# A change to a kernel

A Trainium2 kernel in Tile. Each change is traced through the code before it is run; then its result is given, and at the end why.

## The inputs

From the reference program:

~~~python
D_MODEL = 1024
BATCH = 1
SEQ = 1024
DEPTH = 2
HEAD_DIM = 64
BLOCK = 128
DIFF_HEADS = 6
DIFF_QK_DIM = HEAD_DIM // 2
DIFF_V_DIM = HEAD_DIM
DIFF_WIDTH = DIFF_HEADS * DIFF_V_DIM
GMLP_GROUPS = 4
GMLP_GROUP_DIM = 64
GMLP_WIDTH = GMLP_GROUPS * GMLP_GROUP_DIM
CHUNK = 128
SWA_HEADS = 6
SWA_KV_HEADS = 2
SWA_GROUP = SWA_HEADS // SWA_KV_HEADS
SWA_WIDTH = SWA_HEADS * HEAD_DIM
WINDOW = 128
MIX_WIDTH = DIFF_WIDTH + GMLP_WIDTH + SWA_WIDTH
IN_SIZES = (DIFF_HEADS * 2 * DIFF_QK_DIM, DIFF_HEADS * 2 * DIFF_QK_DIM, DIFF_WIDTH,
            GMLP_WIDTH, GMLP_WIDTH,
            SWA_WIDTH, SWA_KV_HEADS * HEAD_DIM, SWA_KV_HEADS * HEAD_DIM)
IN_WIDTH = 384 + 384 + 384 + 256 + 256 + 384 + 128 + 128
D_FF = ((-(-8 * D_MODEL // 3) + 255) // 256) * 256
PLE_DIM = 256
N_ATTN_HEADS = DIFF_HEADS + SWA_HEADS
ALIBI_MAX_EXP = 8.0
EPS = 1e-6
NEG_INF = -1e30
kernel_name = 'hybrid_parallel_group_encoder_block'
_drawn_inputs = setup_inputs
def setup_inputs(seed: int = 0) -> dict:
    key = jax.random.key(seed)
    ks = jax.random.split(key, 24)
    def nrm(k, shape, scale):
        return jax.random.normal(k, shape, jnp.float32) * scale
    def gain(k, shape):
        return 1.0 + 0.05 * jax.random.normal(k, shape, jnp.float32)
    L = DEPTH
    return {
        'x': nrm(ks[0], (BATCH, SEQ, D_MODEL), 1.0),
        'p': nrm(ks[1], (DEPTH, BATCH, SEQ, PLE_DIM), 1.0),
        'g_pre_mix': gain(ks[2], (L, D_MODEL)),
        'w_in': nrm(ks[3], (L, D_MODEL, IN_WIDTH), D_MODEL ** -0.5),
        'lam_q1': nrm(ks[4], (L, DIFF_QK_DIM), 0.1),
        'lam_k1': nrm(ks[5], (L, DIFF_QK_DIM), 0.1),
        'lam_q2': nrm(ks[6], (L, DIFF_QK_DIM), 0.1),
        'lam_k2': nrm(ks[7], (L, DIFF_QK_DIM), 0.1),
        'g_diff_sub': gain(ks[8], (L, DIFF_V_DIM)),
        'gmlp_ln_g': gain(ks[9], (L, GMLP_WIDTH)),
        'gmlp_ln_b': nrm(ks[10], (L, GMLP_WIDTH), 0.02),
        'w_spatial': nrm(ks[11], (L, GMLP_GROUPS, CHUNK, CHUNK), CHUNK ** -0.5),
        'b_spatial': gain(ks[12], (L, GMLP_GROUPS, CHUNK)),
        'swa_sinks': nrm(ks[13], (L, SWA_HEADS), 0.5),
        'w_out': nrm(ks[14], (L, MIX_WIDTH, D_MODEL), MIX_WIDTH ** -0.5),
        'g_post_mix': gain(ks[15], (L, D_MODEL)),
        'g_pre_ffn': gain(ks[16], (L, D_MODEL)),
        'w_ffn_in': nrm(ks[17], (L, D_MODEL, 2 * D_FF), D_MODEL ** -0.5),
        'w_ffn_out': nrm(ks[18], (L, D_FF, D_MODEL), D_FF ** -0.5),
        'g_post_ffn': gain(ks[19], (L, D_MODEL)),
        'w_ple_up': nrm(ks[20], (L, PLE_DIM, D_MODEL), PLE_DIM ** -0.5),
        'w_ple_gate': nrm(ks[21], (L, D_MODEL, D_MODEL), D_MODEL ** -0.5),
        'g_ple_gate': gain(ks[22], (L, D_MODEL)),
        'g_ple_post': gain(ks[23], (L, D_MODEL)),
    }
def setup_inputs(seed=0):
    import zlib
    import numpy as np
    out = dict(_drawn_inputs(seed))
    spreads = {}
    factors = {'lam_q2': 7.857, 'gmlp_ln_b': 5.204, 'swa_sinks': 5.932, 'g_ple_gate': 4.39}
    for name, (base, spread) in spreads.items():
        noise = np.random.default_rng([zlib.crc32(name.encode()), seed]).standard_normal(out[name].shape)
        drawn = base * np.exp(spread * noise) if base else spread * noise
        out[name] = __import__('jax').numpy.asarray(drawn.astype(out[name].dtype))
    for name, factor in factors.items():
        out[name] = (out[name] * factor).astype(out[name].dtype)
    return out
~~~

## The kernel

This version passes the check below. Parts that the changes do not touch are left out, as marked.

~~~python
import math
from contextlib import ExitStack
import numpy as np
import concourse.bass as bass
import concourse.tile as tile
from concourse import mybir
from concourse.masks import make_identity
from concourse._compat import with_exitstack
F32 = mybir.dt.float32
F32R = mybir.dt.float32r
F16 = mybir.dt.float16
BF16 = mybir.dt.bfloat16
# ... lines 13 to 15 left out
AX = mybir.AxisListType
P = 128
DM = 1024
S = 1024
NT = S // P
KT = DM // P
DEPTH = 2
HD = 64
DH = 6
SH = 6
GROUPS = 4
DFF = 2816
ND = DFF // P
PLE = 256
EPS = 1e-6
BIG = 1e32
HUGE = 3.0e38
C_AQ, C_AK, C_AV, C_BU, C_BV, C_CQ, C_CK, C_CV = 0, 384, 768, 1152, 1408, 1664, 2048, 2176
SLOPES = [float(np.exp2(np.float32(-8.0) * np.float32(k) / np.float32(12.0))) for k in range(1, 13)]
SWA_SLOPES, DIFF_SLOPES = SLOPES[:SH], SLOPES[SH:]
SCORE_BANKS = (0, 2)
PROJ_BANKS = (5, 6, 7)
AV_BANKS = (6, 7)
PT_BANKS = (4, 5)
FILL = "q03RrQ21"
FILL_FIRST = 5
STACK_AT = {11: (2,), 20: (3, 4, 5)}
WIDE_P = set(range(2, 28, 3)) | set(range(28, 38))
# ... lines 44 to 50 stand in the diff
    tc: tile.TileContext,
    x, p, g_pre_mix, w_in, lam_q1, lam_k1, lam_q2, lam_k2, g_diff_sub,
    gmlp_ln_g, gmlp_ln_b, w_spatial, b_spatial, swa_sinks, w_out, g_post_mix,
    g_pre_ffn, w_ffn_in, w_ffn_out, g_post_ffn, w_ple_up, w_ple_gate,
    g_ple_gate, g_ple_post, out,
):
    nc = tc.nc
    sb = ctx.enter_context(tc.tile_pool(name="sb", bufs=1))
    psp = ctx.enter_context(tc.tile_pool(name="ps", bufs=1, space=bass.MemoryType.PSUM))
    drp = ctx.enter_context(tc.tile_pool(name="dr", bufs=1, space=bass.MemoryType.DRAM))
    uid = [0]
    def nm(s):
        uid[0] += 1
        return f"{s}_{uid[0]}"
    def new(tag, shape, dt=F32):
        return sb.tile(shape, dt, tag=tag, name=nm(tag), bufs=BUFS[tag])
    def stat(k):
        if spos[0] + k > 256:
            spos[0] = 0
        spos[0] += k
        return stats[:, spos[0] - k : spos[0]]
    banks = psp.tile([P, 8, 512], F32, name="banks")
    stamp, held = list(range(8)), set()
    def pick(starts, width, hold):
        ok = [i for i in starts if not held & set(range(i, i + width))]
        i = min(ok, key=lambda j: max(stamp[j : j + width]))
        for j in range(i, i + width):
            stamp[j] = max(stamp) + 1
            if hold:
                held.add(j)
        return i
    def pbank2(hold=False):
        i = pick(SCORE_BANKS, 2, hold)
        return banks[:, i : i + 2]
    def pbank(among=range(4, 8), hold=False):
        i = pick(among, 1, hold)
        b = banks[:, i]
        bank_of[id(b)] = (i, b)
        return b
    bank_of = {}
    def pfree(b):
# ... lines 92 to 99 stand in the diff
    make_identity(nc, ident)
    neghalf = sb.tile([P, 8], F32, name="neghalf")
    nc.vector.memset(neghalf, -0.5)
    dist = sb.tile([P, 1920], F16, name="dist")
    wtab = sb.tile([P, 384], BF16, name="wtab")
    qscale = sb.tile([P, 8], F32, name="qscale")
    for j in range(3):
        for g in range(2):
            rows = slice(64 * g, 64 * g + 64)
            nc.vector.memset(qscale[rows, j : j + 1], -(32.0 ** -0.5) / DIFF_SLOPES[2 * j + g])
            nc.vector.memset(qscale[rows, 4 + j : 5 + j], -(64.0 ** -0.5) / SWA_SLOPES[j + 3 * g])
# ... lines 111 to 116 stand in the diff
    def split(hi, lo, src, eng):
        nc.scalar.activation(hi, src, AF.Copy)
        eng.tensor_tensor(lo, src, hi.bitcast(F32), op=ALU.subtract)
    def pair(tag):
        if tag in "WF":
# ... lines 122 to 139 stand in the diff
        r = stat(k)
        nc.gpsimd.tensor_tensor(r, v, neghalf[:, :k], op=ALU.pow)
        return r
    def norm(dst, src, junk, g):
        ss = stat(1)
# ... lines 145 to 182 stand in the diff
        for hf in range(2):
            pr = new(tags[hf], [P, 4, PLE])
            nc.sync.dma_start(pr, p[l, 0, hf * 512 : (hf + 1) * 512, :].rearrange("(t p) c -> p t c", p=P))
            for k in range(2):
                pp = pbank()
                for t in range(4):
                    nc.tensor.transpose(pp[:, t * P : (t + 1) * P], pr[:, t, k * P : (k + 1) * P], ident)
                hi = pT[k][0][:, hf * 512 : (hf + 1) * 512]
# ... lines 191 to 197 stand in the diff
        for hf in range(2):
            pe = pbank()
            for k in range(2):
                for a, b in ((0, 0), (0, 1), (1, 0)):
                    nc.tensor.matmul(pe, pT[k][a][:, t * P : (t + 1) * P], wup[k][b][:, hf * 512 : (hf + 1) * 512],
                                     start=(k == 0 and a == 0 and b == 0), stop=(k == 1 and a == 1))
            nc.scalar.activation(ev[:, hf], pe, AF.Copy)
        nc.sync.dma_start(e_d[l][t], ev)
    def load_wb(l, k):
        win = w_in[l]
        rows = slice(k * P, (k + 1) * P)
        return unit("W" if k < 6 else "F", lambda r: [
# ... lines 210 to 222 stand in the diff
        ti = new("P", [P, 1024], I32)
        nc.gpsimd.iota(ti[:, :960], pattern=[[-1, 960]], base=896 - 960 * c, channel_multiplier=1)
        nc.scalar.activation(dist[:, 960 * c : 960 * c + 960], ti[:, :960], AF.Abs)
    tw = new("P", [P, 1024])
    nc.vector.tensor_copy(tw[:, :384], dist[:, 768:1152])
    nc.gpsimd.affine_select(out=tw[:, :384], in_=tw[:, :384], pattern=[[-1, 384]], compare_op=ALU.is_ge,
                            fill=BIG, base=256, channel_multiplier=1)
    nc.gpsimd.affine_select(out=tw[:, :384], in_=tw[:, :384], pattern=[[1, 384]], compare_op=ALU.is_ge,
                            fill=BIG, base=0, channel_multiplier=-1)
    nc.vector.tensor_copy(wtab, tw[:, :384])
    for l in range(DEPTH):
        lam_init = 0.8 - 0.6 * math.exp(-0.3 * l)
        win = w_in[l]
        lay = sb.tile([P, 288], F32, tag="lay", name=nm("lay"), bufs=BUFS["lay"])
        gsub = lay[:, 0:64]
        sinks, nsink = lay[:, 64:70], lay[:, 72:78]
        bsp = lay[:, 80:84]
        nlam = lay[:, 84:85]
        lams = lay[:, 96:224].rearrange("p (a b) -> p a b", b=32)
        nc.sync.dma_start(gsub, g_diff_sub[l : l + 1, :].to_broadcast([P, 64]))
        nc.sync.dma_start(sinks, swa_sinks[l : l + 1, :].to_broadcast([P, 6]))
        nc.sync.dma_start(bsp, b_spatial[l].rearrange("g t -> t g"))
        for i, a in enumerate((lam_q1, lam_q2, lam_k1, lam_k2)):
            nc.sync.dma_start(lams[:, i], a[l : l + 1, :].to_broadcast([P, 32]))
        nc.vector.tensor_scalar(gsub, gsub, 1.0 - lam_init, None, op0=ALU.mult)
        nc.vector.tensor_scalar(nsink, sinks, -1.0, None, op0=ALU.mult)
        lp, le = lay[:, 224:288].rearrange("p (a b) -> p a b", b=32), lay[:, 88:90]
        nc.vector.tensor_tensor(lp, lams[:, 0:2], lams[:, 2:4], op=ALU.mult)
        nc.vector.tensor_reduce(le, lp, axis=AX.X, op=ALU.add)
        nc.scalar.activation(le, le, AF.Exp)
        nc.vector.tensor_tensor(nlam, le[:, 1:2], le[:, 0:1], op=ALU.subtract)
        nc.vector.tensor_scalar(nlam, nlam, -lam_init, None, op0=ALU.add)
        mixp = new("P", [P, 1024])
        wsT, lng, lnb = mixp[:, 0:512], mixp[:, 512:768], mixp[:, 768:1024]
        wsr = new("raw", [P, 1024])
        nc.sync.dma_start(wsr[:, :512].rearrange("t (g s) -> t g s", s=P), w_spatial[l].rearrange("g t s -> t g s"))
        nc.sync.dma_start(lng, gmlp_ln_g[l : l + 1, :].to_broadcast([P, 256]))
        nc.sync.dma_start(lnb, gmlp_ln_b[l : l + 1, :].to_broadcast([P, 256]))
        pw = pbank()
        for g in range(GROUPS):
            nc.tensor.transpose(pw[:, g * P : (g + 1) * P], wsr[:, g * P : (g + 1) * P], ident)
        nc.scalar.activation(wsT, pw, AF.Copy)
# ... lines 265 to 288 stand in the diff
                ps = pbank(PROJ_BANKS)
                cols_mm(ps, w, hf)
                st = new("G", [P, 2, 512], F32R)
                hi, lo = st[:, 0], st[:, 1]
                if qk == 0:
                    sc = qscale[:, j : j + 1]
                    nc.scalar.activation(hi, ps, AF.Copy, scale=sc)
                    nc.vector.scalar_tensor_tensor(lo, ps, sc, hi.bitcast(F32), op0=ALU.mult, op1=ALU.subtract)
                else:
                    nc.scalar.activation(hi, ps, AF.Copy)
                    nc.vector.tensor_tensor(lo, ps, hi.bitcast(F32), op=ALU.subtract)
# ... lines 300 to 306 stand in the diff
                def pieces(r):
                    rv = r.rearrange("p (k c) -> p k c", c=P)
                    return [(rv[:, :, 64 * g : 64 * g + 64],
                             win[:, C_CQ + 64 * (b + 3 * g) : C_CQ + 64 * (b + 3 * g) + 64]
                             .rearrange("(k p) c -> p k c", p=P)) for g in range(2)]
                w = unit("F", pieces, nc.vector)
            else:
                w = cols_unit("F", win, C_CK)
            for hf in range(2):
# ... lines 316 to 322 stand in the diff
                    if hf == 0:
                        ck.append(new("W", [P, 2, S])[:, 0])
                    nc.scalar.activation(ck[0][:, hf * 512 : (hf + 1) * 512], ps, AF.Copy)
                yield
        def swa(t, b):
            k0, k1 = max(0, t - 1), min(NT, t + 2)
            nk = k1 - k0
            off = (k0 - t + 1) * P
            n = nk * P
            nmx, ssum = stat(2), stat(2)
            pr = new("G", [P, 2, 512])
            sc2 = pbank2()
            for g in range(2):
                h = b + 3 * g
                sc = sc2[:, g]
                rows = slice(64 * g, 64 * g + 64)
                nc.tensor.matmul(sc[:, :n], c_view(t, b)[rows], ck[0][rows, k0 * P : k1 * P],
                                 start=True, stop=True)
            for g in range(2):
                h = b + 3 * g
                sc = sc2[:, g]
                pg = pr[:, g, :n]
                nc.vector.tensor_tensor_reduce(pg, sc[:, :n], wtab[:, off : off + n], SWA_SLOPES[h],
                                               nsink[:, h : h + 1], ALU.add, ALU.min, nmx[:, g : g + 1])
                nc.scalar.activation(pg, pg, AF.Exp, bias=nmx[:, g : g + 1], scale=-1.0, accum_out=ssum[:, g : g + 1])
            es = stat(2)
            nc.vector.tensor_tensor(es, nmx, sinks[:, b : b + 4 : 3], op=ALU.add)
            nc.scalar.activation(es, es, AF.Exp)
            yield
            po = pbank(AV_BANKS, hold=True)
            for g in range(2):
                pt = pbank(PT_BANKS)
                for j in range(nk):
                    nc.tensor.transpose(pt[:, j * P : (j + 1) * P], pr[:, g, j * P : (j + 1) * P], ident)
                pT_ = new("PT", [P, 512])
                nc.scalar.activation(pT_[:, :n], pt[:, :n], AF.Copy)
                for j in range(nk):
                    nc.tensor.matmul(po[64 * g : 64 * g + 64, 0:P],
                                     vt(k0 + j, 384 + 64 * g, 64), pT_[:, j * P : (j + 1) * P],
                                     start=(j == 0), stop=(j == nk - 1))
            nc.vector.tensor_tensor(ssum, ssum, es, op=ALU.add)
            rd = stat(2)
            nc.vector.reciprocal(rd, ssum)
            oT = new("O", [P, P])
            nc.scalar.activation(oT, po[:, 0:P], AF.Copy)
            pb = po[:, 256:384]
            nc.tensor.transpose(pb, oT, ident)
            nc.vector.tensor_tensor(c_view(t, b).rearrange("p (g d) -> p g d", g=2), pb.rearrange("p (g d) -> p g d", g=2),
# ... lines 371 to 379 stand in the diff
                for i2 in range(2):
                    src = bass.AP(base.tensor, base.offset + (0 if qk == 0 else S * i2),
                                  [[S if qk == 0 else 0, 2], [2 * S, 32], [1, S]])
                    nc.sync.dma_start(dst[64 * i2 : 64 * i2 + 64, qk].bitcast(F32), src)
            return dst
        def diff(h, t, slots, i):
            nmx, s = stat(2), stat(2)
            if i not in WIDE_P:
                pr = [new("P", [P, 1024]) for _ in range(2)]
            else:
                pw = new("W", [P, 2, 1024])
                pr = [pw[:, 0], pw[:, 1]]
            for c in range(2):
                sc = pbank2()
                for hf in range(2):
                    nc.tensor.matmul(sc[:, hf], slots[c][:, 0, t * P : (t + 1) * P],
                                     slots[c][:, 1, hf * 512 : (hf + 1) * 512], start=True, stop=True)
                pc = pr[c]
                nc.vector.tensor_tensor_reduce(pc, sc.rearrange("p a b -> p (a b)"),
                                               dist[:, 896 - 128 * t : 1920 - 128 * t], DIFF_SLOPES[h], HUGE,
                                               ALU.add, ALU.min, nmx[:, c : c + 1])
                nc.scalar.activation(pc, pc, AF.Exp, bias=nmx[:, c : c + 1], scale=-1.0, accum_out=s[:, c : c + 1])
            yield
            r = stat(2)
            nc.vector.reciprocal(r, s)
            cc = stat(1)
            nc.vector.tensor_scalar(cc, r[:, 1:2], s[:, 0:1], nlam, op0=ALU.mult, op1=ALU.mult)
            if i % 2:
                nc.gpsimd.tensor_scalar(pr[1], pr[1], cc, 1.0, op0=ALU.mult, op1=ALU.mult)
                nc.gpsimd.tensor_tensor(pr[0], pr[0], pr[1], op=ALU.add)
            else:
                nc.vector.scalar_tensor_tensor(pr[0], pr[1], cc, pr[0], op0=ALU.mult, op1=ALU.add)
            po = pbank(AV_BANKS, hold=True)
            for hf in range(2):
                pt = pbank(PT_BANKS)
                for j in range(4):
                    c0 = (hf * 4 + j) * P
                    nc.tensor.transpose(pt[:, j * P : (j + 1) * P], pr[0][:, c0 : c0 + P], ident)
                pT_ = new("PT", [P, 512])
                nc.scalar.activation(pT_, pt, AF.Copy)
                for j in range(4):
                    kt = hf * 4 + j
                    col = slice(64 * (kt % 2), 64 * (kt % 2) + 64)
                    nc.tensor.matmul(po[col, 0:P], vt(kt, 64 * h, 64), pT_[:, j * P : (j + 1) * P],
                                     start=(kt < 2), stop=(kt >= NT - 2))
            oT = new("O", [P, P])
# ... lines 426 to 432 stand in the diff
                nc.vector.tensor_scalar(y, pb[:, 0:64], r[:, 0:1], None, op0=ALU.mult)
            nc.vector.scalar_tensor_tensor(y, pb[:, 64:128], r[:, 0:1], y, op0=ALU.mult, op1=ALU.add)
# ... lines 435 to 441 stand in the diff
            ss = stat(6)
            nc.vector.tensor_reduce(ss, sv, axis=AX.X, op=ALU.add)
# ... lines 444 to 451 stand in the diff
                if k < 5:
                    wo.append(rows_unit("F" if k < 2 else "W", w_out[l], k, nc.gpsimd))
                else:
                    wo.append(unit("W", lambda r: [(r[64 * g : 64 * g + 64],
                                                       w_out[l, 640 + 64 * (k - 5) + 192 * g :
                                                             704 + 64 * (k - 5) + 192 * g, :]) for g in range(2)], nc.gpsimd))
        def mix_out(t):
# ... lines 459 to 475 stand in the diff
            for g in gens:
# ... lines 477 to 487 stand in the diff
        slots = {h: [stack(h, 0), stack(h, 1)] for h in range(2)}
        fill = chain([(proj_c(int(c)) if c in "0123" else proj_qk(1 + "qrQR".index(c) // 2, "qrQR".index(c) % 2, "F"))
                      for c in FILL])
        for _ in range(FILL_FIRST):
            next(fill)
        seq = [(h, t) for h in (0, 1, 2, 3) for t in range(NT)]
        seq += [(h, t) for t in range(NT) for h in (4, 5)]
        pend, spend = [], []
        ns, nf = 0, FILL_FIRST
        for i in range(len(seq) + 2):
            if i < len(seq):
                h, t = seq[i]
                for hh in STACK_AT.get(i, ()):
                    slots[hh] = [stack(hh, 0), stack(hh, 1)]
                if i == GAINS_AT:
                    gpm = gain("G", g_post_mix, l)
                    gpf = gain("G", g_pre_ffn, l)
                g = diff(h, t, slots[h], i)
                next(g)
                pend.append((g, h, t))
                if i >= WO_AT:
                    load_wo(1)
                while nf < min(16, FILL_FIRST + 0.558 * (i + 1)):
                    next(fill)
                    nf += 1
                while ns < min(24, 0.629 * (i - 5)):
                    sg = swa(ns % 8, [int(f) for f in FILL if f in "012"][ns // 8])
                    next(sg)
                    spend.append(sg)
                    ns += 1
            while len(spend) > (1 if ns < 24 else 0):
                next(spend.pop(0))
            while pend and (len(pend) > 1 or i >= len(seq) + (len(pend) < 2)):
                g, h, t = pend.pop(0)
                next(g)
                if h == 5 and t >= MIX_LAG:
                    next(mix_step, None)
                if i >= len(seq):
                    break
# ... lines 527 to 575 stand in the diff
            ss = stat(2)
# ... lines 577 to 583 stand in the diff
                nc.scalar.activation(junk, junk, AF.Square, accum_out=ss[:, hf : hf + 1])
                nc.vector.tensor_tensor(y[:, cols], sg, eg[:, cols], op=ALU.mult)
            sm = stat(1)
            nc.vector.tensor_tensor(sm, ss[:, 0:1], ss[:, 1:2], op=ALU.add)
# ... lines 588 to 605 stand in the diff
                yield
                yield
# ... lines 608 to 627 stand in the diff
def skew(fn, n, leads):
    gens = [fn(i) for i in range(n)]
    for s in range(-max(leads), n - min(leads)):
        for d in leads:
            if 0 <= s + d < n:
                next(gens[s + d])
        yield
def rstd_var(nc, stat, neghalf, var):
    v = stat(1)
    nc.vector.tensor_scalar(v, var, EPS, None, op0=ALU.add)
    r = stat(1)
    nc.gpsimd.tensor_tensor(r, v, neghalf[:, :1], op=ALU.pow)
    return r
_INS = ["x", "p", "g_pre_mix", "w_in", "lam_q1", "lam_k1", "lam_q2", "lam_k2", "g_diff_sub",
        "gmlp_ln_g", "gmlp_ln_b", "w_spatial", "b_spatial", "swa_sinks", "w_out", "g_post_mix",
        "g_pre_ffn", "w_ffn_in", "w_ffn_out", "g_post_ffn", "w_ple_up", "w_ple_gate",
        "g_ple_gate", "g_ple_post"]
_OUTS = [((1, 1024, 1024), "float32")]
def kernel(**inputs):
    import numpy as _np
    import concourse.bacc as _bacc
    import concourse.tile as _tile
    from concourse import mybir as _mybir
    from concourse.bass_utils import run_bass_kernel_spmd as _run
    nc = _bacc.Bacc("TRN2", target_bir_lowering=False, num_devices=1, dynamic_dma_scratch_size=1024)
    arrays, args = {}, []
    for name in _INS:
        a = _np.ascontiguousarray(inputs[name])
        arrays[f"in_{name}_dram"] = a
        args.append(nc.dram_tensor(f"in_{name}_dram", a.shape, _mybir.dt.from_np(a.dtype), kind="ExternalInput").ap())
    for i, (shape, dtype) in enumerate(_OUTS):
        dt = _mybir.dt.from_np(_np.dtype(dtype))
        args.append(nc.dram_tensor(f"out_{i}_dram", shape, dt, kind="ExternalOutput").ap())
# ... lines 661 to 665 left out
~~~

## The check

Each version is built for the chip and then run in the instruction-level simulator with its race detector on. The run must end, and the outputs must be finite and agree with the reference within bounds. A version can fail by a data race, a semaphore race, a deadlock, NaN or inf, wrong values, a read of memory that it has not written, or a refusal by the build. The simulator fills memory that was never written with NaN and refuses most reads of bytes that still belong to an earlier tile. Tile gives a tile its slot at its first write; tiles of one tag take their slots in the order in which the code first writes them, while other ready work may be reordered; a deadlock over slots is found when the kernel is built.

## Change 1, to the kernel above

~~~diff
--- before.py
+++ after.py
@@ -44,7 +44,7 @@
 MIX_LAG = 3
 GAINS_AT = 44
 WO_AT = 37
-BUFS = {"W": 6, "F": 2, "raw": 2, "V": 4, "P": 4, "PT": 3, "G": 2, "O": 3, "lay": 1}
+BUFS = {"W": 6, "F": 2, "raw": 2, "A": 7, "P": 4, "PT": 3, "G": 2, "O": 3, "lay": 1}
 @with_exitstack
 def encoder_kernel(
     ctx: ExitStack,
@@ -92,8 +92,17 @@
         i = bank_of[id(b)][0]
         held.discard(i)
         stamp[i] = max(stamp) + 1
-    X = sb.tile([P, NT, 2, DM], F32R, name="X")
-    T = sb.tile([P, NT, DM], F32, name="T")
+    def region(dt=F32):
+        return new("A", [P, 4, 1024], dt)
+    def rows_regions():
+        a = [region(), region()]
+        def row(t):
+            return a[t // 4][:, t % 4]
+        row.a = a
+        return row
+    def x_regions():
+        x = [[region(F32R) for _ in range(2)] for _ in range(2)]
+        return x, lambda t: (x[t // 4][0][:, t % 4], x[t // 4][1][:, t % 4])
     stats = sb.tile([P, 256], F32, name="stats")
     spos = [0]
     ident = sb.tile([P, P], F32, name="ident")
@@ -111,6 +120,7 @@
     x1_d = [[drp.tile([P, DM], F32, name=f"x1_{l}_{t}") for t in range(NT)] for l in range(DEPTH)]
     x3_d = [[drp.tile([P, DM], F32, name=f"x3_{l}_{t}") for t in range(NT)] for l in range(DEPTH - 1)]
     e_d = [[drp.tile([P, DM], F32, name=f"e_{l}_{t}") for t in range(NT)] for l in range(DEPTH)]
+    f_d = [[drp.tile([P, 2, 512], F32, name=f"f_{l}_{d}") for d in range(ND)] for l in range(DEPTH)]
     pre_d = [[drp.tile([P, 2, S], F32, name=f"pre_{l}_{b}") for b in range(6)] for l in range(DEPTH)]
     def x_src(l, t):
         return x[0, t * P : (t + 1) * P, :] if l == 0 else x3_d[l - 1][t]
@@ -122,18 +132,18 @@
             w = new(tag, [P, 2, 1024], F32R)
             return w[:, 0], w[:, 1]
         return new(tag, [P, 1024], F32R), new(tag, [P, 1024], F32R)
-    def unit(tag, pieces, eng=nc.vector, r=None):
+    def unit(tag, pieces, eng=nc.vector, r=None, w=None):
         r = new("raw", [P, 1024]) if r is None else r
         for view, src in pieces(r):
             nc.sync.dma_start(view, src)
-        w = pair(tag)
+        w = pair(tag) if w is None else w
         split(w[0], w[1], r, eng)
         return w
     def cols_unit(tag, w, c0, eng=nc.vector):
         return unit(tag, lambda r: [(r.rearrange("p (k c) -> p k c", c=P),
                                      w[:, c0 : c0 + P].rearrange("(k p) c -> p k c", p=P))], eng)
-    def rows_unit(tag, w, k, eng=nc.vector, r=None):
-        return unit(tag, lambda r: [(r, w[k * P : (k + 1) * P, :])], eng, r)
+    def rows_unit(tag, w, k, eng=nc.vector, r=None, to=None):
+        return unit(tag, lambda r: [(r, w[k * P : (k + 1) * P, :])], eng, r, to)
     def rstd(ss, k, n):
         v = stat(k)
         nc.vector.tensor_scalar(v, ss, 1.0 / n, EPS, op0=ALU.mult, op1=ALU.add)
@@ -145,38 +155,41 @@
         nc.scalar.activation(junk, src, AF.Square, accum_out=ss)
         r = rstd(ss, 1, DM)
         nc.vector.scalar_tensor_tensor(dst, src, r, g, op0=ALU.mult, op1=ALU.mult)
-    def to_X(src, t):
+    def transposes(src, hf):
+        pt = pbank()
+        for j in range(4):
+            c = (hf * 4 + j) * P
+            nc.tensor.transpose(pt[:, j * P : (j + 1) * P], src[:, c : c + P], ident)
+        return pt
+    def to_X(src, dst):
         for hf in range(2):
-            pt = pbank()
-            for j in range(4):
-                c = (hf * 4 + j) * P
-                nc.tensor.transpose(pt[:, j * P : (j + 1) * P], src[:, c : c + P], ident)
-            hi = X[:, t, 0, hf * 512 : (hf + 1) * 512]
+            pt = transposes(src, hf)
+            hi = dst[0][:, hf * 512 : (hf + 1) * 512]
             nc.scalar.activation(hi, pt, AF.Copy)
-            nc.vector.tensor_tensor(X[:, t, 1, hf * 512 : (hf + 1) * 512], pt, hi.bitcast(F32), op=ALU.subtract)
-    def gain(tag, g, l):
-        t = new(tag, [P, DM])
+            nc.vector.tensor_tensor(dst[1][:, hf * 512 : (hf + 1) * 512], pt, hi.bitcast(F32), op=ALU.subtract)
+    def gain(tag, g, l, t=None):
+        t = new(tag, [P, DM]) if t is None else t
         nc.sync.dma_start(t, g[l : l + 1, :].to_broadcast([P, DM]))
         return t
-    def rows_step(ps, t, units, k, halves=(0, 1)):
+    def rows_step(ps, x, units, k, halves=(0, 1)):
         for a, b in ((0, 0), (0, 1), (1, 0)):
             for hf in halves:
-                nc.tensor.matmul(ps[:, hf], X[:, t, a, k * P : (k + 1) * P], units[k][b][:, hf * 512 : (hf + 1) * 512],
+                nc.tensor.matmul(ps[:, hf], x[a][:, k * P : (k + 1) * P], units[k][b][:, hf * 512 : (hf + 1) * 512],
                                  start=(k == 0 and a == 0 and b == 0), stop=(k == len(units) - 1 and a == 1))
-    def rows_mm(units):
+    def rows_mm(units, x):
         done = {}
         def get(t):
             if t not in done:
                 done[t] = pbank2()
                 for k in range(len(units)):
-                    rows_step(done[t], t, units, k)
+                    rows_step(done[t], x(t), units, k)
             return done[t]
         return get
     def cols_mm(po, w, half):
         for k in range(KT):
             for a, b in ((0, 0), (0, 1), (1, 0)):
                 nc.tensor.matmul(po, w[a][:, k * P : (k + 1) * P],
-                                 X[:, 4 * half : 4 * half + 4, b, k * P : (k + 1) * P],
+                                 X[half][b][:, :, k * P : (k + 1) * P],
                                  start=(k == 0 and a == 0 and b == 0), stop=(k == KT - 1 and a == 1))
     def ple_prep(l, tags):
         pT = [pair("P") for _ in range(2)]
@@ -191,7 +204,9 @@
                 nc.scalar.activation(hi, pp, AF.Copy)
                 nc.vector.tensor_tensor(pT[k][1][:, hf * 512 : (hf + 1) * 512], pp, hi.bitcast(F32),
                                         op=ALU.subtract)
-        wup = [rows_unit("V", w_ple_up[l], k, r=T[:, 6 + k] if l == 0 else None) for k in range(2)]
+        wr = region(F32R)
+        wup = [rows_unit(None, w_ple_up[l], k, r=T(6 + k) if l == 0 else None, to=(wr[:, 2 * k], wr[:, 2 * k + 1]))
+               for k in range(2)]
         return wup, pT
     def ple_up(l, t, wup, pT, tag):
         ev = new(tag, [P, 2, 512])
@@ -210,13 +225,15 @@
             (r[:, 0:384], win[rows, C_AV : C_AV + 384]),
             (r[:, 384:512], win[rows, C_CV : C_CV + 128]),
             (r[:, 512:1024], win[rows, C_BU : C_BU + 512])])
+    T = rows_regions()
+    X, xt = x_regions()
     up = ple_prep(0, "FF")
     gm = gain("G", g_pre_mix, 0)
     wb = []
     for t in range(NT):
-        nc.sync.dma_start(T[:, t], x_src(0, t))
-        norm(T[:, t], T[:, t], new("PT", [P, DM], BF16), gm)
-        to_X(T[:, t], t)
+        nc.sync.dma_start(T(t), x_src(0, t))
+        norm(T(t), T(t), new("PT", [P, DM], BF16), gm)
+        to_X(T(t), xt(t))
         ple_up(0, t, *up, "G")
         wb.append(load_wb(0, t))
     for c in range(2):
@@ -265,24 +282,23 @@
         wb = wb if l == 0 else []
         while len(wb) < KT:
             wb.append(load_wb(l, len(wb)))
-        bmm = rows_mm(wb)
-        V = []
+        bmm = rows_mm(wb, xt)
+        V = region()
+        def vt(t, c0, n):
+            c0 += (t % 2) * 512
+            return V[:, t // 2, c0 : c0 + n]
         for t in range(NT):
-            if t % 2 == 0:
-                V.append(new("V", [P, 2, 512]))
             ps = bmm(t)
-            nc.scalar.activation(V[t // 2][:, t % 2], ps[:, 0], AF.Copy)
-            nc.scalar.activation(T[:, t, 384:640], ps[:, 1, 0:256], AF.Copy)
+            nc.scalar.activation(vt(t, 0, 512), ps[:, 0], AF.Copy)
+            nc.scalar.activation(T(t)[:, 384:640], ps[:, 1, 0:256], AF.Copy)
             bs, mv = stat(6), stat(2)
             nc.vector.bn_stats(bs, ps[:, 1, 256:512])
             nc.vector.bn_aggr(mv, bs)
             r = rstd_var(nc, stat, neghalf, mv[:, 1:2])
-            vn = T[:, t, 640:896]
+            vn = T(t)[:, 640:896]
             nc.vector.tensor_scalar(vn, ps[:, 1, 256:512], mv[:, 0:1], r, op0=ALU.subtract, op1=ALU.mult)
             nc.vector.tensor_tensor(vn, vn, lng, op=ALU.mult)
             nc.vector.tensor_tensor(vn, vn, lnb, op=ALU.add)
-        def vt(t, c0, n):
-            return V[t // 2][:, t % 2, c0 : c0 + n]
         def proj_qk(j, qk, tag):
             w = cols_unit(tag, win, (C_AQ, C_AK)[qk] + j * P)
             for hf in range(2):
@@ -300,7 +316,7 @@
                 nc.sync.dma_start(pre_d[l][2 * j + qk][:, :, hf * 512 : (hf + 1) * 512], st.bitcast(F32))
                 yield
         def c_view(t, b):
-            return T[:, t, 640 + P * b : 768 + P * b]
+            return T(t)[:, 640 + P * b : 768 + P * b]
         ck = []
         def proj_c(b):
             if b < 3:
@@ -316,7 +332,7 @@
                 ps = pbank(PROJ_BANKS)
                 cols_mm(ps, w, hf)
                 if b < 3:
-                    nc.scalar.activation(c_view(slice(4 * hf, 4 * hf + 4), b),
+                    nc.scalar.activation(T.a[hf][:, :, 640 + P * b : 768 + P * b],
                                          ps.rearrange("p (t c) -> p t c", c=P),
                                          AF.Copy, scale=qscale[:, 4 + b : 5 + b])
                 else:
@@ -371,9 +387,14 @@
                                     rd.unsqueeze(2).to_broadcast([P, 2, 64]), op=ALU.mult)
             pfree(po)
             yield
+        late = []
         def stack(h, c):
-            i = 2 * h + c - 4
-            dst = X[:, i] if h >= 4 else new("W", [P, 2, S], F32R)
+            if h >= 4:
+                if c == 0:
+                    late.append(region(F32R))
+                dst = late[-1][:, 2 * c : 2 * c + 2]
+            else:
+                dst = new("W", [P, 2, S], F32R)
             b0 = (h % 2) * 64 + c * 32
             for qk in range(2):
                 base = pre_d[l][2 * (h // 2) + qk][b0 : b0 + 32]
@@ -426,7 +447,7 @@
             (nc.scalar.copy if i > 40 else nc.vector.tensor_copy)(oT, po[:, 0:P])
             pb = po[:, 256:384]
             nc.tensor.transpose(pb, oT, ident)
-            y = T[:, t, 64 * h : 64 * h + 64]
+            y = T(t)[:, 64 * h : 64 * h + 64]
             if i < 32:
                 nc.scalar.activation(y, pb[:, 0:64], AF.Copy, scale=r[:, 0:1])
             else:
@@ -435,7 +456,7 @@
             pfree(po)
             yield
         def diff_norm(t):
-            ya = T[:, t, 0:384].rearrange("p (h d) -> p h d", d=64)
+            ya = T(t)[:, 0:384].rearrange("p (h d) -> p h d", d=64)
             sq = new("PT", [P, 512])
             sv = sq[:, :384].rearrange("p (h d) -> p h d", d=64)
             nc.scalar.activation(sv, ya, AF.Square)
@@ -444,8 +465,40 @@
             r = rstd(ss, 6, 64)
             nc.vector.tensor_tensor(sv, ya, r.unsqueeze(2).to_broadcast([P, 6, 64]), op=ALU.mult)
             nc.vector.tensor_tensor(ya, sv, gsub.unsqueeze(1).to_broadcast([P, 6, 64]), op=ALU.mult)
-        wo = []
-        omm = rows_mm(wo)
+        wo, yT = [], []
+        omm = rows_mm(wo, lambda t: (yT[0][:, t % 2 * 2], yT[0][:, t % 2 * 2 + 1]))
+        HT1, HT2, B = [], [], {}
+        def low(out, v, hi):
+            nc.vector.tensor_tensor(out, v, hi.bitcast(F32), op=ALU.subtract)
+        def bview(i):
+            if i not in B:
+                B[i] = region(F32R).rearrange("p (a h) c -> p a (h c)", a=2)
+            return [B[i][:, a].rearrange("p (k s c) -> p s k c", k=4, c=P) for a in range(2)]
+        def quarter(r, h):
+            return r[:, h * 512 : (h + 1) * 512].rearrange("p (k c) -> p k c", c=P)
+        def operand(i, s, x, y=None, op=None, eng=nc.vector):
+            hi, lo = [v[:, s] for v in bview(i)]
+            v = x
+            if y is not None:
+                v = new("PT", [P, 512]).rearrange("p (k c) -> p k c", c=P)
+                eng.tensor_tensor(v, x, y, op=op)
+            nc.scalar.activation(hi, v, AF.Copy)
+            low(lo, v, hi)
+        def first_operands(s):
+            b11, b21 = quarter(HT1[0][:, s], 0), quarter(HT1[0][:, s], 1)
+            operand(2, s, b11)
+            operand(4, s, b21, b11, ALU.subtract, nc.gpsimd)
+        def slice_operands(s):
+            b11, b22 = quarter(HT1[0][:, s], 0), quarter(HT2[s], 1)
+            operand(5, s, b22)
+            operand(1, s, b11, b22, ALU.add, nc.vector if s == 3 else nc.gpsimd)
+        def sums(s):
+            operand(3, s, quarter(HT2[s], 0), quarter(HT2[s], 1), ALU.subtract)
+            (nc.vector if s == 3 else nc.gpsimd).tensor_tensor(HT2[s], HT1[0][:, s], HT2[s], op=ALU.add)
+        def last_operands():
+            for i in (6, 7):
+                for s in range(4):
+                    operand(i, s, quarter(HT2[s], i - 6))
         def load_wo(n):
             for _ in range(min(n, KT - len(wo))):
                 k = len(wo)
@@ -459,17 +512,34 @@
             load_wo(KT)
             diff_norm(t)
             yield
-            to_X(T[:, t], t)
+            if t == 0:
+                yT.append(region(F32R))
+            to_X(T(t), (yT[0][:, t % 2 * 2], yT[0][:, t % 2 * 2 + 1]))
             yield
             ps = omm(t)
-            norm(T[:, t], ps.rearrange("p a b -> p (a b)"), T[:, t], gpm)
-            xr = new("P", [P, DM])
+            norm(T(t), ps.rearrange("p a b -> p (a b)"), T(t), gpm)
+            xr = new("P" if t < 4 else "raw", [P, DM])
             nc.sync.dma_start(xr, x_src(l, t))
-            nc.gpsimd.tensor_tensor(T[:, t], T[:, t], xr, op=ALU.add)
-            nc.sync.dma_start(x1_d[l][t], T[:, t])
-            norm(T[:, t], T[:, t], xr, gpf)
-            yield
-            to_X(T[:, t], t)
+            nc.gpsimd.tensor_tensor(T(t), T(t), xr, op=ALU.add)
+            nc.sync.dma_start(x1_d[l][t], T(t))
+            norm(T(t), T(t), xr, gpf)
+            yield
+            if t == 0:
+                HT1.append(region())
+            if t >= 4:
+                HT2.append(new("P", [P, DM]))
+            if t == 7:
+                for s in range(3):
+                    sums(s)
+            h = HT1[0][:, t] if t < 4 else HT2[t - 4]
+            for hf in range(2):
+                nc.scalar.activation(h[:, hf * 512 : (hf + 1) * 512], transposes(T(t), hf), AF.Copy)
+            if t >= 4:
+                first_operands(t - 4)
+                slice_operands(t - 4)
+            if t == 7:
+                sums(3)
+                last_operands()
             yield
         mix_step = skew(mix_out, NT, (2, 1, 0, -1))
         def chain(gens):
@@ -477,11 +547,12 @@
                 yield from g
         def gmlp():
             for g in range(GROUPS):
-                pm = pbank()
-                pv = pm.rearrange("p (t c) -> p t c", c=64)
-                nc.tensor.matmul(pv, wsT[:, g * P : (g + 1) * P], T[:, :, 640 + 64 * g : 704 + 64 * g], start=True, stop=True)
-                ub = T[:, :, 384 + 64 * g : 448 + 64 * g]
-                nc.vector.scalar_tensor_tensor(ub, pv, bsp[:, g : g + 1], ub, op0=ALU.add, op1=ALU.mult)
+                for hf in range(2):
+                    pv = pbank()[:, 0:256].rearrange("p (t c) -> p t c", c=64)
+                    nc.tensor.matmul(pv, wsT[:, g * P : (g + 1) * P], T.a[hf][:, :, 640 + 64 * g : 704 + 64 * g],
+                                     start=True, stop=True)
+                    ub = T.a[hf][:, :, 384 + 64 * g : 448 + 64 * g]
+                    nc.vector.scalar_tensor_tensor(ub, pv, bsp[:, g : g + 1], ub, op0=ALU.add, op1=ALU.mult)
             yield
         for _ in chain((proj_qk(0, 0, "W"), proj_qk(0, 1, "W"), gmlp())):
             pass
@@ -527,49 +598,103 @@
         for _ in mix_step:
             pass
         wfi, wfo = w_ffn_in[l], w_ffn_out[l]
+        def ffn_weights(d):
+            R = new("F", [P, 2, 2, 512])
+            for j in range(2):
+                nc.sync.dma_start(R[:, j].rearrange("p h (k c) -> p (h k) c", c=P),
+                                  wfi[:, j * DFF + d * P : j * DFF + (d + 1) * P].rearrange("(k p) c -> p k c", p=P))
+            Sa, Sd, S1 = new("G", [P, 2, 512]), new("G", [P, 2, 512]), new("PT", [P, 512])
+            H4, L4, M4 = [new("W", [P, 4, 512], F32R) for _ in range(3)]
+            M2 = new("raw", [P, 2, 512], F32R)
+            nc.gpsimd.tensor_tensor(Sa, R[:, :, 0], R[:, :, 1], op=ALU.add)
+            nc.scalar.activation(H4[:, 0:2], Sa, AF.Copy)
+            nc.scalar.activation(M4[:, 3], R[:, 1, 1], AF.Copy)
+            nc.scalar.activation(M4[:, 2], R[:, 0, 0], AF.Copy)
+            nc.gpsimd.tensor_tensor(S1, R[:, 0, 0], R[:, 1, 1], op=ALU.add)
+            nc.gpsimd.tensor_tensor(Sd, R[:, 0], R[:, 1], op=ALU.subtract)
+            nc.scalar.activation(M4[:, 1], S1, AF.Copy)
+            nc.scalar.activation(H4[:, 2:4], Sd, AF.Copy)
+            low(L4[:, 0:2], Sa, H4[:, 0:2])
+            low(M2[:, 1], R[:, 1, 1], M4[:, 3])
+            low(M2[:, 0], R[:, 0, 0], M4[:, 2])
+            low(M4[:, 0], S1, M4[:, 1])
+            low(L4[:, 2:4], Sd, H4[:, 2:4])
+            return {1: (M4[:, 1], M4[:, 0]), 2: (H4[:, 1], L4[:, 1]), 3: (M4[:, 2], M2[:, 0]), 4: (M4[:, 3], M2[:, 1]),
+                    5: (H4[:, 0], L4[:, 0]), 6: (H4[:, 2], L4[:, 2]), 7: (H4[:, 3], L4[:, 3])}
+        def product(w, i):
+            bank = pbank(range(8), hold=True)
+            for k in range(4):
+                for a, b in ((0, 0), (0, 1), (1, 0)):
+                    nc.tensor.matmul(bank, w[i][a][:, k * P : (k + 1) * P], B[i][:, b, k * 512 : (k + 1) * 512],
+                                     start=k == 0 and a + b == 0, stop=k == 3 and a == 1)
+            return bank
+        def ffn_in(d):
+            w = ffn_weights(d)
+            g, u = new("P", [P, 2, 512]), new("P", [P, 2, 512])
+            m2 = product(w, 2)
+            nc.scalar.activation(u[:, 0], m2, AF.Copy)
+            pfree(m2)
+            m4 = product(w, 4)
+            m1 = product(w, 1)
+            nc.scalar.activation(g[:, 0], m1, AF.Copy)
+            pfree(m1)
+            nc.gpsimd.tensor_tensor(u[:, 1], g[:, 0], u[:, 0], op=ALU.subtract)
+            m3 = product(w, 3)
+            nc.vector.tensor_tensor(g[:, 0], m4, g[:, 0], op=ALU.add)
+            nc.vector.tensor_tensor(u[:, 0], m4, u[:, 0], op=ALU.add)
+            pfree(m4)
+            nc.scalar.activation(g[:, 1], m3, AF.Copy)
+            pfree(m3)
+            nc.gpsimd.tensor_tensor(u[:, 1], u[:, 1], g[:, 1], op=ALU.add)
+            m5 = product(w, 5)
+            nc.vector.tensor_tensor(g[:, 0], g[:, 0], m5, op=ALU.subtract)
+            nc.vector.tensor_tensor(g[:, 1], m5, g[:, 1], op=ALU.add)
+            pfree(m5)
+            nc.scalar.activation(g[:, 1], g[:, 1], AF.Silu)
+            m6 = product(w, 6)
+            nc.vector.tensor_tensor(u[:, 1], u[:, 1], m6, op=ALU.subtract)
+            pfree(m6)
+            nc.vector.tensor_tensor(g[:, 1], g[:, 1], u[:, 1], op=ALU.mult)
+            m7 = product(w, 7)
+            nc.vector.tensor_tensor(g[:, 0], m7, g[:, 0], op=ALU.add)
+            pfree(m7)
+            nc.scalar.activation(g[:, 0], g[:, 0], AF.Silu)
+            nc.vector.tensor_tensor(g[:, 0], g[:, 0], u[:, 0], op=ALU.mult)
+            nc.sync.dma_start(f_d[l][d], g)
+        for d in range(ND):
+            ffn_in(d)
+        T = rows_regions()
         for c in range(ND // 2):
             if l > 0:
                 if c == 1:
                     up = ple_prep(l, "GG")
                 if 2 <= c < 2 + NT:
                     ple_up(l, c - 2, *up, "G")
-            fs, ws = [], []
-            for d in (2 * c, 2 * c + 1):
-                wg = cols_unit("W", wfi, d * P)
-                wu = cols_unit("W", wfi, DFF + d * P)
-                f = new("F", [P, 2, S], F32R)
-                for hf in range(2):
-                    ps = pbank2()
-                    cols_mm(ps[:, 0], wg, hf)
-                    cols_mm(ps[:, 1], wu, hf)
-                    sg = new("PT", [P, 512])
-                    nc.scalar.activation(sg, ps[:, 0], AF.Silu)
-                    nc.vector.tensor_tensor(sg, sg, ps[:, 1], op=ALU.mult)
-                    hi = f[:, 0, hf * 512 : (hf + 1) * 512]
-                    nc.scalar.activation(hi, sg, AF.Copy)
-                    nc.vector.tensor_tensor(f[:, 1, hf * 512 : (hf + 1) * 512], sg, hi.bitcast(F32), op=ALU.subtract)
-                fs.append(f)
-                ws.append(rows_unit("W", wfo, d))
+            ds = (2 * c, 2 * c + 1)
+            fs = [unit("FW"[c % 2], lambda r: [(r, f_d[l][d].rearrange("p a c -> p (a c)"))]) for d in ds]
+            ws = [rows_unit("W", wfo, d) for d in ds]
             for t in range(NT):
                 for hf in range(2):
-                    po = pbank()
+                    po = pbank(range(8))
                     for i in range(2):
                         for a, b in ((0, 0), (0, 1), (1, 0)):
-                            nc.tensor.matmul(po, fs[i][:, a, t * P : (t + 1) * P], ws[i][b][:, hf * 512 : (hf + 1) * 512],
+                            nc.tensor.matmul(po, fs[i][a][:, t * P : (t + 1) * P], ws[i][b][:, hf * 512 : (hf + 1) * 512],
                                              start=(i == 0 and a == 0 and b == 0), stop=(i == 1 and a == 1))
-                    acc = T[:, t, hf * 512 : (hf + 1) * 512]
+                    acc = T(t)[:, hf * 512 : (hf + 1) * 512]
                     if c == 0:
                         nc.scalar.activation(acc, po, AF.Copy)
                     else:
                         nc.vector.tensor_tensor(acc, po, acc, op=ALU.add)
+        X, xt = x_regions()
+        gv = region()
         gpo = gain("G", g_post_ffn, l)
         gpg = gain("G", g_ple_gate, l)
-        gpp = gain("V", g_ple_post, l)
-        gnx = gain("V", g_pre_mix, l + 1) if l + 1 < DEPTH else None
+        gpp = gain(None, g_ple_post, l, gv[:, 0])
+        gnx = gain(None, g_pre_mix, l + 1, gv[:, 1]) if l + 1 < DEPTH else None
         wg = [rows_unit("W" if k < 6 else "F", w_ple_gate[l], k, nc.gpsimd) for k in range(KT)]
-        gmm = rows_mm(wg)
+        gmm = rows_mm(wg, xt)
         def ple_tail(t):
-            e, eg, y = new("V", [P, DM]), new("G", [P, DM]), new("P", [P, DM])
+            e, eg, y = gv[:, 1], new("G", [P, DM]), new("P", [P, DM])
             nc.sync.dma_start(e, e_d[l][t])
             nc.gpsimd.tensor_tensor(eg, e, gpp, op=ALU.mult)
             ps = pbank2()
@@ -577,7 +702,7 @@
             for hf in range(2):
                 cols = slice(hf * 512, (hf + 1) * 512)
                 for k in range(KT):
-                    rows_step(ps, t, wg, k, (hf,))
+                    rows_step(ps, xt(t), wg, k, (hf,))
                 sg, junk = new("PT", [P, 512]), new("PT", [P, 512])
                 nc.scalar.activation(sg, ps[:, hf], AF.Sigmoid)
                 nc.vector.tensor_tensor(junk, sg, e[:, cols], op=ALU.mult)
@@ -588,18 +713,18 @@
             r = rstd(sm, 1, DM)
             for hf in range(2):
                 cols = slice(hf * 512, (hf + 1) * 512)
-                nc.vector.scalar_tensor_tensor(y[:, cols], y[:, cols], r, T[:, t, cols], op0=ALU.mult, op1=ALU.add)
+                nc.vector.scalar_tensor_tensor(y[:, cols], y[:, cols], r, T(t)[:, cols], op0=ALU.mult, op1=ALU.add)
                 nc.sync.dma_start(out[0, t * P : (t + 1) * P, cols], y[:, cols])
         def ple(t):
             junk = new("PT", [P, DM], BF16)
-            norm(T[:, t], T[:, t], junk, gpo)
-            xr = new("V", [P, DM])
+            norm(T(t), T(t), junk, gpo)
+            xr = gv[:, 2]
             nc.sync.dma_start(xr, x1_d[l][t])
-            nc.gpsimd.tensor_tensor(T[:, t], T[:, t], xr, op=ALU.add)
+            nc.gpsimd.tensor_tensor(T(t), T(t), xr, op=ALU.add)
             h1 = new("P", [P, DM])
-            norm(h1, T[:, t], h1, gpg)
-            yield
-            to_X(h1, t)
+            norm(h1, T(t), h1, gpg)
+            yield
+            to_X(h1, xt(t))
             yield
             if l + 1 == DEPTH and t + 1 == NT:
                 ple_tail(t)
@@ -608,20 +733,20 @@
             ps = gmm(t)
             sg = new("P", [P, DM])
             nc.scalar.activation(sg, ps.rearrange("p a b -> p (a b)"), AF.Sigmoid)
-            er = new("V", [P, DM])
+            er = gv[:, 3]
             nc.sync.dma_start(er, e_d[l][t])
             nc.vector.tensor_tensor(sg, sg, er, op=ALU.mult)
             norm(sg, sg, er, gpp)
-            nc.vector.tensor_tensor(T[:, t], T[:, t], sg, op=ALU.add)
+            nc.vector.tensor_tensor(T(t), T(t), sg, op=ALU.add)
             if l + 1 < DEPTH:
-                nc.sync.dma_start(x3_d[l][t], T[:, t])
+                nc.sync.dma_start(x3_d[l][t], T(t))
                 h2 = new("P", [P, DM])
-                norm(h2, T[:, t], h2, gnx)
+                norm(h2, T(t), h2, gnx)
             else:
-                nc.sync.dma_start(out[0, t * P : (t + 1) * P, :], T[:, t])
+                nc.sync.dma_start(out[0, t * P : (t + 1) * P, :], T(t))
             yield
             if l + 1 < DEPTH:
-                to_X(h2, t)
+                to_X(h2, xt(t))
             yield
         for _ in skew(ple, NT, (2, 1, 0, -1)):
             pass
~~~

### Trace

1. The hunks in order.
   - `BUFS`: tag V (4 slots) goes, tag A (7 slots) comes.
   - `X`, `T`: fixed tiles become `region()` tiles of tag A, [P,4,1024].
   - `f_d`: new DRAM tiles, one per `d`.
   - `unit`, `rows_unit`: optional ready-made destination.
   - `transposes`, `to_X`, `gain`, `rows_step`, `rows_mm`, `cols_mm`: the operand is passed in or indexed `X[half][b]`.
   - `ple_prep`: `wup` lives in a region `wr`.
   - `V`, `vt`, `c_view`, `proj_c`, gmlp: new indexing; gmlp splits into two halves.
   - `stack`: heads 4 and 5 get `late` regions.
   - mix_out: `yT`, `HT1`, `HT2` (tag P), `B[1..7]`.
   - FFN in: seven products with held banks, result to `f_d`.
   - FFN out: reads `f_d`. ple: `gv` region.

2. Space. A takes 7 x 16384 = 114688 bytes per partition. Removed: X 8·2·1024·4 = 65536, T 32768, V 4·4096 = 16384, in total 114688. Equal. New shapes in old tags: R and H4/L4/M4 are 8192 bytes, the size of a `pair("W")` tile; M2 is 4096 in raw; Sa and Sd are 4096 in G; S1 is 2048 in PT. No slot grows.

3. A slots at the start. Tiles: T two, X four, `wr` one, together 7. T(6) is written before `wr`, and `wr` last serves `ple_up(0, 7)`. `V = region()` is first written by the copy out of `bmm(0)`; its slot comes from `wr`. Live: T2, X4, V = 7. Closes.

4. Does `late` find slots? It is written at i = 20. X is read by `cols_mm` in `fill`. At i = 19 the limit is min(16, 5 + 0.558·20 = 16.16), so nf = 16, which is all 8 letters of `FILL` times 2 halves. All four X regions have seen their last read. Live: T2, V, late2 = 5.

5. Mix. `skew(mix_out, NT, (2, 1, 0, -1))` starts at s = -2 and does stage 0 of s+2, stage 1 of s+1, stage 2 of s, stage 3 of s-1. The calls inside the loop come for h = 5, t = 3..7, so s = -2..2. `yT` is written at s = -1 (6 live) and `HT1` at s = 1 (7 live: T2, V, late2, yT, HT1). The remaining steps come after every diff, so V and both `late` regions are free.
   - s = 5 (t = 4): B2, B4, B5, B1 want 4 slots. Free: V, late, late, and T.a[0], whose last read is stage 3 of t = 3 at s = 4. Exactly 4.
   - s = 8 (t = 7): B3 needs one; yT's last reader, `omm(7)`, ran at s = 7. B6 takes T.a[1], last read by `transposes(T(7), hf)`. B7 takes HT1, last read in `sums(3)`.
   
   Each wait is on work written earlier in the code, so there is no cycle.

6. Is `yT` overwritten too early? Stage 1 of t+1 writes parity (t+1)%2 in step s = t, before `omm(t)` reads parity t%2. The previous reader of the written parity, `omm(t-1)`, was in step s-1. Different rows; closes.

7. Tag P. `HT2` holds all 4 slots from t = 7. Other P users: `xr` for t < 4 (last at s = 3) and diff's `pr`, both over. For t >= 4 `xr` comes from raw. The next P writer is `u` in `ffn_in(0)`, after `last_operands`. No P tile is requested while all four are held.

8. Operand layout. `B[i]` is [P,2,2048]; `bview` splits it (k s c), so the write for s lands at k·512 + s·128 + c. `product` reads `k * 512 : (k + 1) * 512`, 512 columns = s·128 + c, all tokens of a half. s = 0..3 fills every column in both hi and lo before any product. `quarter(r, h)` gives feature blocks 4h..4h+3, as `transposes` stored them.

9. Algebra. Let Ajh be the weights with j = gate/up and h = K half; Bhj the activations, j = token half. The B operands: 1 b11+b22, 2 b11, 3 b12-b22, 4 b21-b11, 5 b22. `sums` leaves HT2 = HT1+HT2, so 6 is b11+b12 and 7 is b21+b22. Weights: 1 A11+A22, 2 `H4[:, 1]` = A21+A22, 3 A11, 4 A22, 5 A11+A12, 6 `H4[:, 2]` = A11-A21, 7 A12-A22.
   
   u0 = m2+m4 = A21b11+A22b21, correct. g0 = m1+m4-m5+m7, correct for gate, first half. g1 = m3+m5, correct. u1 = m1-m2+m3-m6. Is the minus a fault? Weight 6 is A11-A21, the negative of the usual term, so the subtraction restores it. Correct.

10. Order inside. Does `sums(0..2)` change HT2 before its readers? `slice_operands(s)` for s = 0..2 ran at t = 4..6; s = 3 has its own `sums(3)` after `slice_operands(3)`. In `ffn_in`, u1 = g0-u0 stands before g0 and u0 are rewritten, and the framework orders that write after the read.

11. Low parts: `M4[:, 0]` pairs with S1, `M2[:, 0]` with A11, `M2[:, 1]` with A22, L4 with H4 by index. The returned dictionary matches. Every part is written before use.

12. PSUM. `product` holds one bank; at most two (m4, m1 or m4, m3) stay held, each freed after its last read. Start is only at k = 0, (0,0); stop at k = 3, a = 1. One 512-column bank per matmul agrees with the Trainium skill's PSUM page. Vector adds take one PSUM input each, and no gpsimd line touches PSUM, also as that page demands. Different engines on one bank are ordered through the single `banks` tile.

13. Slots in FFN in. Per d: W 3 of 6, F 1 of 2, raw 1 of 2, G 2 of 2, P 2 of 4, PT 1 of 3. Sa and Sd of the next d wait only for the `low` reads of this one. d = 21 is like d = 0.

14. FFN out. `g` [P,2,512] puts tokens 0..511 in row 0 and the rest in row 1; `p a c -> p (a c)` reads tokens 0..1023 in order. The lambdas over `d` run inside `unit`, so late binding does no harm. Even c: 2 F and 2 W; odd c: 4 W of 6. T's two regions reuse B slots.

15. Layer 1. `ple_prep` at c = 1 takes `wr` beside T2; 4 P tiles are free since FFN in is over. `wr` is last read at c = 9. Then gv, X4, T2 = 7. From layer 0, gv ends before layer 1's V. `e = gv[:, 1]` in `ple_tail` occurs only where `gnx` is None. `xr` and `er` have one row each; the next DMA waits for the readers.

16. Split indexing. `x_regions` gives `x[t // 4][hi/lo][:, t % 4]`, and `X[half][b][:, :, k*P..]` covers four t, 512 columns. gmlp's 4·64 = 256 columns fit `pbank()[:, 0:256]`. `proj_c` writes [P,4,128] at `T.a[hf]`. The `vt` offset (t%2)·512 + 448 + 64 = 1024 stays in the row.

17. Weighing. No fault was found. The riskiest place is tag A at t = 4 and t = 7 of the mix, with all seven slots in use; it closes because `transposes(T(7), hf)`, `omm(7)` and `sums(3)` precede the first writes of B6, B3 and B7. What is left is rounding from one level of the seven-product scheme, with hi and lo parts kept, which should stay small. The forecast is a pass.

Verdict before the run: it passes the check (chance of passing: 87 in 100).

### Result

The version passed the check. It also gave the right result on a Trainium2 chip.

## Why change 1 passed

A near version deadlocked:

~~~text
DeadlockException: Deadlock detected!
Tile F_501_5382 (needed by I-5383, InstDMACopy from kernel.py::600) is waiting for a slot of tag 'F' of pool 'sb' (bufs=2); all of that tag's slots are held by F_481_5136, F_491_5259.
Tile A_476_5119 (needed by I-5122, InstActivation from kernel.py::485) is waiting for a slot of tag 'A' of pool 'sb' (bufs=7); all of that tag's slots are held by A_431_4433, A_449_4868, A_450_4871, A_452_4876, A_453_4879, A_466_5085, A_471_5102.
Tile PT_480_5132 (needed by I-5133, InstTensorTensor from kernel.py::484) is waiting for a slot of tag 'PT' of pool 'sb' (bufs=3); all of that tag's slots are held by PT_477_5120, PT_478_5124, PT_479_5128.
[cut]
~~~

From that version to this one (the hunks that bear on the fault; one other is left out):

~~~diff
--- before.py
+++ after.py
@@ -493,11 +493,11 @@
             operand(5, s, b22)
             operand(1, s, b11, b22, ALU.add, nc.vector if s == 3 else nc.gpsimd)
+        def sums(s):
+            operand(3, s, quarter(HT2[s], 0), quarter(HT2[s], 1), ALU.subtract)
+            (nc.vector if s == 3 else nc.gpsimd).tensor_tensor(HT2[s], HT1[0][:, s], HT2[s], op=ALU.add)
         def last_operands():
-            for i, h, src, op in ((3, 0, None, ALU.subtract), (6, 0, HT1, ALU.add), (7, 1, HT1, ALU.add)):
+            for i in (6, 7):
                 for s in range(4):
-                    if i == 3:
-                        operand(3, s, quarter(HT2[s], 0), quarter(HT2[s], 1), op)
-                    else:
-                        operand(i, s, quarter(HT1[0][:, s], h), quarter(HT2[s], h), op, (nc.vector, nc.gpsimd)[s % 2])
+                    operand(i, s, quarter(HT2[s], i - 6))
         def load_wo(n):
             for _ in range(min(n, KT - len(wo))):
@@ -529,4 +529,7 @@
             if t >= 4:
                 HT2.append(new("P", [P, DM]))
+            if t == 7:
+                for s in range(3):
+                    sums(s)
             h = HT1[0][:, t] if t < 4 else HT2[t - 4]
             for hf in range(2):
@@ -536,4 +539,5 @@
                 slice_operands(t - 4)
             if t == 7:
+                sums(3)
                 last_operands()
             yield
~~~

The tightest place is tag A at the end of the mix. B1, B2, B4, B5, B3 and B6 hold six slots, and B7 must take the slot of `HT1`. That is possible only if no read of `HT1` waits for B7. Here `sums(s)` adds `HT1` into `HT2[s]` in place, `sums(3)` comes before `last_operands()`, and `operand(i, s, quarter(HT2[s], i - 6))` passes no `y`. So items 6 and 7 neither read `HT1` nor take a PT tile.

In the near version `operand(i, s, quarter(HT1[0][:, s], h), quarter(HT2[s], h), ...)` made each sum in a PT tile. Counting the printed tile names, A_476_5119 is likely B7 and PT_477_5120, PT_478_5124 and PT_479_5128 its sums for s = 0 to 2. PT_480_5132, needed by I-5133, is then the sum for s = 3. It still has to read `HT1`, likely A_431_4433, and needs one of three PT slots. Those slots are held until their copies into B7 run, and B7 waits for the slot of `HT1`. The tag F wait is likely downstream.

The rule comes from the message and the check's text: a tile waits until a slot of its tag is released. A reader still due keeps the holder's slot.

The trace in hindsight. Step 5 decided it: B7 takes the slot of `HT1`, "last read in `sums(3)`", and its count of seven slots recounts correctly. It did not look at tag PT, whose three slots closed the near version's cycle; here items 6 and 7 take none.

Step 13 is false in "wait only for the `low` reads": the ScalarE copies into `H4[:, 0:2]` and `H4[:, 2:4]` also read Sa and Sd. Slots are still free after both.

The result settles the rounding doubt of step 17 for the inputs checked. No verdict rested on left-out lines.

To carry over. When operands are built in tiles that take over the slot of their own source, check that the last read of that source needs neither the new tile nor a scratch slot held by copies waiting for it.
